# A change to a kernel

A Trainium2 kernel in Tile. Each change is traced through the code before it is run; then its result is given, and at the end why.

## The inputs

From the reference program:

~~~python
D_MODEL = 1024
BATCH = 1
SEQ = 1024
DEPTH = 2
GRID_W = 64
CTX_LEN = 256
HEAD_DIM = 64
GLA_HEADS = 4
NA_HEADS = 6
SWA_HEADS = 6
SWA_KV_HEADS = 2
GLA_W = GLA_HEADS * HEAD_DIM
NA_W = NA_HEADS * HEAD_DIM
SWA_W = SWA_HEADS * HEAD_DIM
SWA_KV_W = SWA_KV_HEADS * HEAD_DIM
MIX_WIDTH = GLA_W + NA_W + SWA_W
GLA_RANK = 16
GLA_TAU = 16.0
GLA_CHUNK = 64
NA_KH = 8
NA_KW = 16
NA_QW = 16
NA_CB = NA_KW + NA_QW
SWA_WINDOW = 128
SWA_BLOCK = 128
ROPE_THETA = 10000.0
NORM_EPS = 1e-6
D_FF = -(-8 * D_MODEL // (3 * 256)) * 256
IN_SPLITS = (GLA_W, GLA_W, GLA_W, GLA_W, GLA_RANK, GLA_RANK, NA_W, NA_W, NA_W, SWA_W, SWA_KV_W, SWA_KV_W)
IN_WIDTH = sum(IN_SPLITS)
kernel_name = 'hybrid_parallel_head_groups_dit'
_drawn_inputs = setup_inputs
def setup_inputs(seed: int = 0) -> dict:
    key = jax.random.key(seed)
    ks = jax.random.split(key, 24)
    f32 = jnp.float32
    D = D_MODEL
    def nrm(k, shape, s):
        return jax.random.normal(k, shape, f32) * s
    return {
        'x': nrm(ks[0], (BATCH, SEQ, D), 1.0),
        'c': nrm(ks[1], (BATCH, D), 1.0),
        'ctx': nrm(ks[2], (BATCH, CTX_LEN, D), 1.0),
        'c_ctx': nrm(ks[3], (D,), 1.0),
        'w_mod': nrm(ks[4], (DEPTH, D, 6 * D), 0.5 * D ** -0.5),
        'b_mod': nrm(ks[5], (DEPTH, 6 * D), 0.02),
        'norm_mix': 1.0 + nrm(ks[6], (DEPTH, D), 0.05),
        'norm_ffn': 1.0 + nrm(ks[7], (DEPTH, D), 0.05),
        'w_in': nrm(ks[8], (DEPTH, D, IN_WIDTH), D ** -0.5),
        'gla_wa2_f': nrm(ks[9], (DEPTH, GLA_RANK, GLA_W), GLA_RANK ** -0.5),
        'gla_ba_f': nrm(ks[10], (DEPTH, GLA_W), 0.5),
        'gla_wa2_b': nrm(ks[11], (DEPTH, GLA_RANK, GLA_W), GLA_RANK ** -0.5),
        'gla_ba_b': nrm(ks[12], (DEPTH, GLA_W), 0.5),
        'gla_norm': 1.0 + nrm(ks[13], (DEPTH, GLA_W), 0.05),
        'na_rpb': nrm(ks[14], (DEPTH, NA_HEADS, 2 * NA_KH - 1, 2 * NA_KW - 1), 0.1),
        'swa_sink': nrm(ks[15], (DEPTH, SWA_HEADS), 0.5),
        'w_out': nrm(ks[16], (DEPTH, MIX_WIDTH, D), MIX_WIDTH ** -0.5),
        'w_gate': nrm(ks[17], (DEPTH, D, D_FF), D ** -0.5),
        'w_up': nrm(ks[18], (DEPTH, D, D_FF), D ** -0.5),
        'w_down': nrm(ks[19], (DEPTH, D_FF, D), D_FF ** -0.5),
        'final_norm': 1.0 + nrm(ks[20], (D,), 0.05),
    }
def setup_inputs(seed=0):
    import zlib
    import numpy as np
    out = dict(_drawn_inputs(seed))
    spreads = {}
    factors = {'norm_mix': 3.772,
     'gla_wa2_f': 3.36,
     'gla_wa2_b': 3.295,
     'gla_norm': 7.884,
     'na_rpb': 8.0,
     'swa_sink': 8.0,
     'norm_ffn': 6.167}
    for name, (base, spread) in spreads.items():
        noise = np.random.default_rng([zlib.crc32(name.encode()), seed]).standard_normal(out[name].shape)
        drawn = base * np.exp(spread * noise) if base else spread * noise
        out[name] = jnp.asarray(drawn.astype(out[name].dtype))
    for name, factor in factors.items():
        out[name] = (out[name] * factor).astype(out[name].dtype)
    return out
~~~

## The kernel

This version passes the check below. Parts that the changes do not touch are left out, as marked.

~~~python
import math
from contextlib import ExitStack
import numpy as np
import concourse.bass as bass
import concourse.tile as tile
from concourse import mybir
from concourse.masks import make_identity
from concourse._compat import with_exitstack
F32 = mybir.dt.float32
F32R = mybir.dt.float32r
I32 = mybir.dt.int32
AF = mybir.ActivationFunctionType
ALU = mybir.AluOpType
AX = mybir.AxisListType
PSUM = bass.MemoryType.PSUM
DRAM = bass.MemoryType.DRAM
D = 1024
KD = 8
T = 1024
C = 256
N = T + C
DEPTH = 2
FF = 2816
NF = FF // 128
EPS = 1e-6
BIG = 1e30
B0, B1, BC = (0, 512), (512, 512), (1024, 256)
KR = (4, 16)
RP_H, RP_W = 23, 63
# ... lines 30 to 76 left out
def hybrid_layers(ctx: ExitStack, tc: tile.TileContext, A, K, out):
    nc = tc.nc
    V, S, G, PE, SY = nc.vector, nc.scalar, nc.gpsimd, nc.tensor, nc.sync
    cst = ctx.enter_context(tc.tile_pool(name="cst", bufs=1))
    big = ctx.enter_context(tc.tile_pool(name="big", bufs=1))
    wp = ctx.enter_context(tc.tile_pool(name="wp", bufs=1))
    wk = ctx.enter_context(tc.tile_pool(name="wk", bufs=1))
    sm = ctx.enter_context(tc.tile_pool(name="sm", bufs=8))
    ps = ctx.enter_context(tc.tile_pool(name="ps", bufs=1, space=PSUM))
    dr = ctx.enter_context(tc.tile_pool(name="dr", bufs=1, space=DRAM))
    uid = [0]
    def nm(s):
        uid[0] += 1
        return f"{s}_{uid[0]}"
    def t_h(s, dt=F32R):
        return big.tile([128, N], dt, tag="h", name=nm(s), bufs=16)
    def t_s(s, dt=F32):
        return big.tile([128, N], dt, tag="s5", name=nm(s), bufs=9)
    def t_w2(s, shape=(128, 512), dt=F32):
        return wk.tile(list(shape), dt, tag="w2", name=nm(s), bufs=6)
    def t_ev(s):
        return wk.tile([128, 512], F32, tag="ev", name=nm(s), bufs=2)
    def t_p(s):
        return wk.tile([128, 640], F32, tag="p5", name=nm(s), bufs=4)
    def p_a(s):
        return ps.tile([128, 512], F32, tag="pa", name=nm(s), bufs=2)
    def p_b(s):
        return ps.tile([128, 512], F32, tag="pb", name=nm(s), bufs=3)
    def p_c(s):
        return ps.tile([128, 512], F32, tag="pc", name=nm(s), bufs=3)
    turn = [0]
    def either(f, g, s):
        turn[0] ^= 1
        return (f if turn[0] else g)(s)
    def small(s, w=1):
        return sm.tile([128, w], F32, tag=f"s{w}", name=nm(s), bufs=7)
    ident = cst.tile([128, 128], F32, name="ident")
    make_identity(nc, ident)
    ones = cst.tile([128, 128], F32, name="ones")
    G.memset(ones, 1.0)
    mhalf = cst.tile([128, 40], F32, name="mhalf")
# ... lines 118 to 130 left out
    pv = cst.tile([128, 64], F32, name="pv")
    bmT = cst.tile([128, 96], F32, name="bmT")
    pp = p_b("pp")
    PE.transpose(pp[:, 0:128], rows, ident)
    PE.transpose(pp[:, 128:256], bmrows, ident)
    sT = cst.tile([128, KD, 32], F32, name="sT")
    G.memset(sT, 0.0)
# ... lines 138 to 140 left out
    swam = cst.tile([128, 384], F32, name="swam")
    bones = cst.tile([128, 2], F32, name="bones")
    tri = cst.tile([128, 2, 128], F32, name="tri")
    zsel = cst.tile([112, 2], F32, name="zsel")
    def load_constants():
        SY.dma_start(swam, K["swam"])
        SY.dma_start(bones, K["bones"])
        SY.dma_start(tri, K["tri"].rearrange("d p c -> p d c"))
        SY.dma_start(zsel, K["zsel"])
    modT = [cst.tile([128, 2, 48], F32, name=f"modT{l}") for l in range(DEPTH)]
    av = [cst.tile([128, 2, 2, 8], F32, name=f"av{l}") for l in range(DEPTH)]
    zs = [cst.tile([128, 112], F32, name=f"zs{i}") for i in range(2)]
# ... lines 153 to 156 left out
    fq = cst.tile([128, 40], F32, name="fq")
    wz = [None] * DEPTH
    nsink = [cst.tile([128, 6], F32, name=f"nsink{l}") for l in range(DEPTH)]
    qsc = cst.tile([128, 1], F32, name="qsc")
    G.memset(qsc[0:64], -0.125)
    G.memset(qsc[64:128], 1.0)
    xD = [dr.tile([128, KD, N], F32, name=f"xD{l}") for l in range(DEPTH)]
    yD = [[dr.tile([D, n], F32, name=f"yD{l}_{o}") for (o, n) in (B0, B1, BC)] for l in range(DEPTH)]
    vswD = [dr.tile([N, 128], F32, name=f"vswD{l}") for l in range(DEPTH)]
    vcD = [dr.tile([C, 384], F32, name=f"vcD{l}") for l in range(DEPTH)]
    vD = [dr.tile([T, 384], F32, name=f"vD{l}") for l in range(DEPTH)]
    naD = [[dr.tile([128, N], F32, name=f"naD{l}_{i}") for i in range(6)] for l in range(DEPTH)]
    swD = [[dr.tile([128, N], F32, name=f"swD{l}_{i}") for i in range(4)] for l in range(DEPTH)]
    sgD = [[dr.tile([128, N], F32, name=f"sgD{l}_{i}") for i in range(2)] for l in range(DEPTH)]
    laD = [[dr.tile([128, N], F32, name=f"laD{l}_{i}") for i in range(4)] for l in range(DEPTH)]
    rpD = [dr.tile([6, RP_H, RP_W], F32, name=f"rpD{l}") for l in range(DEPTH)]
    def t_raw(name, shape, dt=F32):
        return wp.tile(shape, dt, tag="wr", name=nm(name), bufs=2)
    def run(gen):
        for _ in gen:
            pass
    def merge(a, b, na, nb, drain=True):
        live = [True, True]
        while live[0] or (drain and live[1]):
            for i, (g, n) in enumerate(((a, na), (b, nb))):
                for _ in range(n):
                    if live[i]:
                        try:
                            r = next(g)
                        except StopIteration:
                            live[i] = False
                            break
                        yield r
    def seq(*gens):
        for g in gens:
            yield from g
    def split(raw, name, shape):
        h = wp.tile(shape, F32R, tag="wh", name=nm(name + "h"), bufs=4)
        S.activation(h, raw, AF.Copy)
        l = wp.tile(shape, F32R, tag="wl", name=nm(name + "l"), bufs=4)
        V.tensor_tensor(l, raw, h.bitcast(F32), ALU.subtract)
        return h, l
    def wcols(w, c0):
        r = t_raw("wr", [128, KD, 128])
        SY.dma_start(r, w[:, c0:c0 + 128].rearrange("(k p) f -> p k f", p=128))
        return split(r, "wc", [128, KD, 128])
    def wtok(w, pieces):
        width = sum(n for _, n in pieces)
        res = []
        for q in range(4):
            r = t_raw("wt", [128, 2, width])
            o = 0
            for c0, n in pieces:
                SY.dma_start(r[:, :, o:o + n],
                             w[256 * q:256 * q + 256, c0:c0 + n].rearrange("(k p) f -> p k f", p=128))
                o += n
            res.append(split(r, "wt", [128, 2, width]))
        return res
    def mod_vectors(l, w):
        for v in range(2):
            V.scalar_tensor_tensor(av[l][:, w, v], modT[l][:, v, 24 * w + 8:24 * w + 16], 1.0,
                                   pv[:, 16 + 16 * w + 8 * l:24 + 16 * w + 8 * l], ALU.add, ALU.mult)
    def modulation_first(l):
        acc = p_a("mod")
        for k in range(KD):
            ws = []
            for hf in range(2):
                r = t_h("wm", F32)
                (SY if hf else S).dma_start(r[:, 0:1024], A["w_mod"][l, k * 128:(k + 1) * 128,
                                                                     hf * 1024:hf * 1024 + 1024])
                ws.append(r)
            for j in range(4):
                PE.matmul(acc[32 * j:32 * j + 32, :], sT[:, k, :], ws[j // 2][:, (j % 2) * 512:(j % 2) * 512 + 512],
                          start=(k == 0), stop=(k == KD - 1), tile_position=(0, 32 * j))
        ev = t_w2("mev")
        V.tensor_copy(ev, acc)
        tp = p_a("modt")
        for i in range(4):
            PE.transpose(tp[:, i * 128:(i + 1) * 128], ev[:, i * 128:(i + 1) * 128], ident)
        for v in range(2):
            V.tensor_tensor(
                modT[l][:, v, 0:16].rearrange("p (j i) -> p j i", i=4),
                tp.rearrange("p (i j r) -> p j i r", i=4, r=32)[:, :, :, v],
                bmT[:, 48 * l:48 * l + 16].rearrange("p (j i) -> p j i", i=4),
                ALU.add)
        mod_vectors(l, 0)
    def modulation(l, u0, u1, alloc, bank):
        for u in range(u0, u1):
            mac = wk.tile([128, 128], F32, tag="mac", name=nm("mac"), bufs=1)
            for q in range(4):
# ... lines 247 to 251 left out
                for k in range(2):
                    for j in range(4):
                        PE.matmul(acc[32 * j:32 * j + 32, 0:128], sT[:, 2 * q + k, :], rv[:, k, 128 * j:128 * j + 128],
                                  start=(k == 0), stop=(k == 1), tile_position=(0, 32 * j))
                if q == 0:
                    V.tensor_copy(mac, acc[:, 0:128])
                else:
                    V.tensor_tensor(mac, mac, acc[:, 0:128], ALU.add)
                yield
            tp = bank("modt")
            PE.transpose(tp[:, 0:128], mac, ident)
            for v in range(2):
                V.tensor_tensor(modT[l][:, v, 4 * u:4 * u + 4],
                                tp[:, 0:128].rearrange("p (j r) -> p j r", r=32)[:, :, v],
                                bmT[:, 48 * l + 4 * u:48 * l + 4 * u + 4], ALU.add)
            if u == 3 or u == 9:
                mod_vectors(l, u // 6)
            yield
    def square_sums(x, blks):
        ss = {o: t_p("ss") for o, _ in blks}
        def add(k, blk):
            o, n = blk
            if k == 0:
                S.activation(ss[o][:, :n], x[0][:, o:o + n], AF.Square)
                return
            sq = t_w2("sq")
            S.activation(sq[:, :n], x[k][:, o:o + n], AF.Square)
            V.tensor_tensor(ss[o][:, :n], ss[o][:, :n], sq[:, :n], ALU.add)
        return ss, add
    def inverse_root(dst, src, scale, n):
        V.tensor_scalar(dst, src, scale, EPS, ALU.mult, ALU.add)
        G.tensor_tensor(dst, dst, mhalf[:, :n], ALU.pow)
    def token_rstd(ss, n):
        pb = p_b("ssb")
        for j in range(n // 128):
            PE.matmul(pb[:, j:j + 1], ss[:, 128 * j:128 * j + 128], ones[:, 0:1], start=True, stop=True)
        rq = small("rq", 8)
        inverse_root(rq[:, :n // 128], pb[:, :n // 128], 1.0 / D, n // 128)
        return rq
    def across(rq, n):
        bc = t_w2("rbc")
        V.tensor_copy(bc[:, :n].rearrange("p (j t) -> p j t", t=128),
                      rq[:, :n // 128].unsqueeze(2).to_broadcast([128, n // 128, 128]))
        pr = p_b("rsb")
        for j in range(n // 128):
            PE.transpose(pr[:, 128 * j:128 * j + 128], bc[:, 128 * j:128 * j + 128], ident)
        rs = t_w2("rs")
        S.activation(rs[:, :n], pr[:, :n], AF.Copy)
        return rs
    def modulate(l, which, t, k, hh, hl, blk):
        o, n = blk
        v = 1 if o == 1024 else 0
        a = av[l][:, which, v, k:k + 1]
        b = modT[l][:, v, 24 * which + k:24 * which + k + 1]
        S.activation(hh[k][:, o:o + n], t, AF.Identity, bias=b, scale=a)
        u = t_w2("u")
        V.tensor_scalar(u[:, :n], t, a, b, ALU.mult, ALU.add)
        V.tensor_tensor(hl[k][:, o:o + n], u[:, :n], hh[k][:, o:o + n].bitcast(F32), ALU.subtract)
    def block_rstd(ss, blk):
        with tc.high_priority(300):
            return across(token_rstd(ss[blk[0]], blk[1]), blk[1])
    def norm_block(l, which, x, rs, hh, hl, blk):
        o, n = blk
        for k in range(KD):
            t = t_w2("nt")
            (G if k % 2 else V).tensor_tensor(t[:, :n], x[k][:, o:o + n], rs[:, :n], ALU.mult)
            modulate(l, which, t[:, :n], k, hh, hl, blk)
            yield
    def proj_T(w, hh, hl, blk, pt):
        o, n = blk
        wh, wl = w
        for k in range(KD):
            for i, (a, b) in enumerate(((wh, hh), (wh, hl), (wl, hh))):
                PE.matmul(pt[:, :n], a[:, k, :], b[k][:, o:o + n],
                          start=(k == 0 and i == 0), stop=(k == KD - 1 and i == 2))
    def proj_tok(ws, hh, hl, t, pt, c0, n):
        for k in range(KD):
            wh, wl = ws[k // 2]
            for i, (a, b) in enumerate(((hh, wh), (hh, wl), (hl, wh))):
                PE.matmul(pt[:, :n], a[k][:, t * 128:(t + 1) * 128], b[:, k % 2, c0:c0 + n],
                          start=(k == 0 and i == 0), stop=(k == KD - 1 and i == 2))
    blkidx = {0: 0, 512: 1, 1024: 2}
    def rev(t, off, dims):
        return bass.AP(tensor=t.tensor, offset=t.offset + off, ap=[list(t.ap[0])] + dims)
    def prep(l):
        raw = t_raw("wzr", [112, 4, 128])
        G.memset(raw, 0.0)
        for d, (w2, b2) in enumerate((("gla_wa2_f", "gla_ba_f"), ("gla_wa2_b", "gla_ba_b"))):
            b = 56 * d
            rv = raw.rearrange("r (p d) c -> r d p c", d=2)
            for r in range(3):
                SY.dma_start(rv[b + 16 * r:b + 16 * r + 16, d], A[w2][l].rearrange("r (p c) -> r p c", c=128))
            for r in range(2):
                SY.dma_start(rv[b + 48 + r:b + 49 + r, d],
                             A[b2][l].rearrange("(o p c) -> o p c", o=1, c=128))
        rf = raw.rearrange("r a b -> r (a b)")
        wz[l] = cst.tile([112, 4, 128], F32R, tag="wz", name=nm("wz"))
        hi = t_w2("wzh", (112, 512), F32R)
        V.tensor_copy(hi, rf)
        lo = t_w2("wzl", (112, 512))
        V.tensor_tensor(lo, rf, hi.bitcast(F32), ALU.subtract)
        V.tensor_scalar(lo, lo, zsel[:, 1:2], None, ALU.mult)
        V.scalar_tensor_tensor(wz[l].rearrange("r a b -> r (a b)"), hi.bitcast(F32), zsel[:, 0:1], lo,
                               ALU.mult, ALU.add)
        SY.dma_start(nsink[l], A["swa_sink"][l:l + 1, :].broadcast_to([128, 6]))
        V.tensor_scalar(nsink[l], nsink[l], -1.0, None, ALU.mult)
        z = t_w2("rz", (6, RP_H * 21))
        G.memset(z, 0.0)
        zv = rpD[l].rearrange("h a b -> h (a b)").rearrange("h (t f) -> h t f", t=3)
        for i in range(3):
            SY.dma_start(zv[:, i], z)
        rb = t_w2("rb", (6, 465))
        SY.dma_start(rb, A["na_rpb"][l].rearrange("h a b -> h (a b)"))
        rv = t_w2("rv", (6, 465))
        V.tensor_scalar(rv, rev(rb, 464, [[-1, 465]]), -1.0, None, ALU.mult)
        SY.dma_start(rpD[l][:, 4:19, 16:47], rv.rearrange("h (a b) -> h a b", b=31))
    def gla(l, hh, hl, ctx_out, before):
        w_in = A["w_in"][l]
        vt = [t_s("gv"), t_s("gv")]
        zaT = t_s("zaT", F32R)
        blks = (BC, B0, B1)
        def vtile(t):
            return vt[t // 5][:, (t % 5) * 256:(t % 5) * 256 + 256]
        def gproj(items, put, with_ctx=True):
            w = [wcols(w_in, c0) for c0, _ in items]
            for blk in blks:
                for job in before.pop(blk[0], []):
                    job()
                for i, (c0, ctx_too) in enumerate(items):
                    if blk is BC and not (ctx_too or with_ctx):
                        continue
                    pt = either(p_a, p_c, "gp")
                    proj_T(w[i], hh, hl, blk, pt)
                    put(i, blk, pt)
                    yield
        kT, qT = [t_s("gk"), t_s("gk")], [t_s("gq"), t_s("gq")]
        dsts = [kT[0], qT[0], kT[1], qT[1]]
        def put_qk(i, blk, pt):
            o, n = blk
            S.activation(dsts[i][:, o:o + n], pt[:, :n], AF.Copy)
        def put_g(i, blk, pt):
            o, n = blk
            ev = t_ev("gg")
            S.activation(ev[:, :n], pt[:, :n], AF.Silu)
            SY.dma_start(sgD[l][i][:, o:o + n], ev[:, :n])
        run(gproj([(256, True), (0, False), (384, True), (128, False)], put_qk, ctx_out))
        run(gproj([(768, False), (896, False)], put_g, ctx_out))
        ws = wtok(w_in, ((512, 256), (1024, 32)))
        for o, n in blks:
            tp = p_b("zt")
            for j in range(n // 128):
                t = o // 128 + j
                pt = either(p_a, p_c, "gvp")
                proj_tok(ws, hh, hl, t, pt, 0, 288)
                S.activation(vtile(t), pt[:, 0:256], AF.Copy)
                z = zs[t % 2]
                zr = z.bitcast(F32R)[:, 0:112].rearrange("p (d c) -> p d c", d=2)
                z3 = z[:, 0:112].rearrange("p (d c) -> p d c", d=2)
                src = pt[:, 256:288].rearrange("p (d c) -> p d c", d=2)
                V.tensor_copy(zr[:, :, 0:16], src)
                V.tensor_copy(zr[:, :, 32:48], src)
                V.tensor_tensor(zr[:, :, 16:32], src, z3[:, :, 0:16], ALU.subtract)
                PE.transpose(tp[:112, j * 128:(j + 1) * 128], z[:, 0:112], ident)
            S.activation(zaT[:112, o:o + n], tp[:112, :n], AF.Copy)
            zps, las = [], []
            for i in range(4):
                zp = (p_b if i < 2 else p_c)("zp")
                for j in range(n // 128):
                    t = o // 128 + j
                    PE.matmul(zp[:, j * 128:(j + 1) * 128], zaT[:112, t * 128:(t + 1) * 128], wz[l][:, i, :],
                              start=True, stop=True)
                la = t_w2("la")
                S.activation(la[:, :n], zp[:, :n], AF.Abs)
                ins = S.activation(la[:, :n], la[:, :n], AF.Exp, scale=-1.0)
                zps.append(zp)
                las.append(la)
            for i in range(4):
                zp, la = zps[i], las[i]
                with tc.issue_after(ins.ins):
                    ins = S.activation(la[:, :n], la[:, :n], AF.Ln, bias=1.0)
                V.scalar_tensor_tensor(la[:, :n], zp[:, :n], 0.0, la[:, :n], ALU.min, ALU.subtract)
                SY.dma_start(laD[l][i][:, o:o + n], la[:, :n])
        oT = [t_s("go") for p in range(2)]
        def chain():
            state = [[None, None], [None, None]]
            for d, blk, visit in ((0, BC, 0), (1, BC, 1), (0, B0, 0), (1, B1, 0), (0, B1, 1), (1, B0, 1)):
                for p in range(2):
                    state[p][d] = yield from gla_block(l, p, d, blk, visit, qT[p], kT[p], oT[p], vtile,
                                                       state[p][d], ctx_out or blk is not BC)
        def finish():
            fb = blks if ctx_out else blks[1:]
            pb = p_b("gms")
            for p in range(2):
                for o, n in fb:
                    sq = t_w2("osq")
                    S.activation(sq[:, :n], oT[p][:, o:o + n], AF.Square)
                    for j in range(n // 128):
                        c = 2 * (10 * p + o // 128 + j)
                        PE.matmul(pb[:, c:c + 2], sq[:, 128 * j:128 * j + 128], bones, start=True, stop=True)
            for p in range(2):
                c0, c1 = 20 * p, 20 * p + (20 if ctx_out else 16)
                inverse_root(fq[:, c0:c1], pb[:, c0:c1], 1.0, c1 - c0)
            for p in range(2):
                gn = pv[:, 56 + 2 * l + p:57 + 2 * l + p]
                for o, n in fb:
                    nt, c = n // 128, 2 * (10 * p + o // 128)
                    sg = t_w2("sg")
                    SY.dma_start(sg[:, :n], sgD[l][p][:, o:o + n])
                    bc = t_w2("bc")
                    V.tensor_copy(bc[:, :n].rearrange("p (j c) -> p j c", c=64),
                                  fq[:, c:c + 2 * nt].unsqueeze(2).to_broadcast([128, 2 * nt, 64]))
                    tp = p_c("fqt")
                    for j in range(nt):
                        PE.transpose(tp[:, 128 * j:128 * j + 128], bc[:, 128 * j:128 * j + 128], ident)
                    ov = oT[p][:, o:o + n]
                    V.scalar_tensor_tensor(ov, ov, gn, tp[:, :n], ALU.mult, ALU.mult)
                    G.tensor_tensor(ov, ov, sg[:, :n], ALU.mult)
                    SY.dma_start(yD[l][blkidx[o]][128 * p:128 * p + 128, :], ov)
                    yield
        return chain, finish
    def gla_block(l, p, d, blk, visit, qT, kT, oT, vtile, st_in, full):
        o, n = blk
        nt, nch = n // 128, n // 64
        la = t_w2("lac")
        SY.dma_start(la[:, :n], laD[l][2 * p + d][:, o:o + n])
        bp = p_b("bp")
        for j in range(nt):
            PE.matmul(bp[:, j * 128:(j + 1) * 128], la[:, j * 128:(j + 1) * 128], tri[:, d, :], start=True, stop=True)
        bv = bp[:, :n].rearrange("p (a b) -> p a b", b=64)
        last = 63 if d == 0 else 0
        dec = small("dec", 8)
        S.activation(dec[:, :nch], bv[:, :, last], AF.Exp, scale=1.0 / 16)
        if full:
            qi, ki = t_w2("qi"), t_w2("ki")
            S.activation(qi[:, :n], bp[:, :n], AF.Exp, scale=1.0 / 16)
            V.tensor_tensor(qi[:, :n], qi[:, :n], qT[:, o:o + n], ALU.mult)
            S.activation(ki[:, :n], bp[:, :n], AF.Exp, scale=-1.0 / 16)
# ... lines 489 to 497 left out
        tp = p_b("ket")
# ... lines 499 to 503 left out
        def csv(c):
            return cs[c % 2][:, (c // 2) * 64:(c // 2) * 64 + 64]
# ... lines 506 to 514 left out
        sx = wk.tile([128, 7, 64], F32, tag="sx", name=nm("sx"), bufs=2)
        st_out = wk.tile([128, 64], F32, tag="gst", name=nm("gst"), bufs=6)
# ... lines 517 to 566 left out
    def swa_proj(l, hh, hl, ctx_out):
        w_in = A["w_in"][l]
        for g in range(2):
            ws = wtok(w_in, ((2208 + 192 * g, 192), (2592 + 64 * g, 64), (2720 + 64 * g, 64)))
            for o, n in (BC, B0, B1):
                sts = []
                for j in range(n // 128):
# ... lines 574 to 583 left out
                    if o < 1024:
                        m4 = tm[:, 0:256].rearrange("p (h a c) -> p h a c", a=2, c=32)
                        rt = wk.tile([128, 96], F32, tag="rt", name=nm("rt"), bufs=2)
# ... lines 587 to 600 left out
                for i in range(2):
# ... lines 602 to 609 left out
                    SY.dma_start(swD[l][2 * g + i][:, o:o + n], ev[:, :n])
    def nv_proj(l, hh, hl):
        w_in = A["w_in"][l]
        ws = wtok(w_in, ((1824, 384),))
        for t in range(10):
            pt = p_a("nvp")
            proj_tok(ws, hh, hl, t, pt, 0, 384)
            ev = t_ev("nvev")
            S.activation(ev[:, :384], pt[:, :384], AF.Copy)
            dst = vD[l][t * 128:(t + 1) * 128, :] if t < 8 else vcD[l][(t - 8) * 128:(t - 7) * 128, :]
            SY.dma_start(dst, ev[:, :384])
            yield
    def nqk_proj(l, hh, hl, ctx_out):
        w_in = A["w_in"][l]
        for p in range(3):
            for qk in range(2):
                w = wcols(w_in, 1056 + 384 * qk + 128 * p)
                for blk in (BC, B0, B1):
# ... lines 628 to 639 left out
                    yield
    def load_dup(src, r0, nn):
        r = t_s("raw")
        for i in range(2):
            SY.dma_start(r[64 * i:64 * i + 64, 0:nn], src[r0:r0 + 64, 0:nn])
        return r
    def make_q(src, r0, nn, alloc):
        r = load_dup(src, r0, nn)
        q = alloc("q", F32R)
        S.activation(q[:, 0:nn], r[:, 0:nn], AF.Copy)
        G.tensor_tensor(q[64:128, 0:nn], r[64:128, 0:nn], q[64:128, 0:nn].bitcast(F32), ALU.subtract)
        return q
    def make_k(src, r0, alloc):
        r = load_dup(src, r0, N)
        k1, k2 = alloc("k1", F32R), alloc("k2", F32R)
        S.activation(k1, r, AF.Copy)
        G.tensor_tensor(k2[0:64], r[0:64], k1[0:64].bitcast(F32), ALU.subtract)
        return k1, k2
    def qk(dst, q, k, qs, ks):
        PE.matmul(dst, qs(q), ks(k[0]), start=True, stop=False)
        PE.matmul(dst, qs(q)[0:64], ks(k[1])[0:64], start=False, stop=True)
    def softmax_pair(nl, emit_loc, emit_ctx, bias, nsk, rr):
        m = small("m", 2)
        sc = p_c("sc")
        pr = [t_p("P") if nsk is not None else wp.tile([128, 640], F32, tag=w, name=nm("P"), bufs=4)
# ... lines 665 to 676 left out
        for i in range(2):
            P = pr[i][:, 0:nl + 256]
# ... lines 679 to 686 left out
    flip = [0]
    def evac(dst, src):
        flip[0] ^= 1
        if flip[0]:
            V.tensor_copy(dst, src)
        else:
            S.activation(dst, src, AF.Copy)
    def pv_pair(pr, nck, vfun, op, bank):
        c = 0
        while c < nck:
# ... lines 697 to 712 left out
            c += w
    def normalised(op, rr, nt, grid=False):
        bc = t_w2("bc")
        n = 128 * nt
        V.tensor_copy(bc[:, :n].rearrange("p (j c) -> p j c", c=64),
                      rr[:, :2 * nt].unsqueeze(2).to_broadcast([128, 2 * nt, 64]))
        rt = p_b("rrt")
# ... lines 720 to 722 left out
        dst, num, den = ys[:, :n], op[:, :n], rt[:, :n]
# ... lines 724 to 729 left out
    def pipeline(tiles):
        before = None
        for scores, values in tiles:
            scores()
            if before:
                before()
            before = values
            yield
        before()
    def swa_mix(l, ctx_out):
# ... lines 740 to 742 left out
        ks = [make_k(swD[l][2 * g + 1], 64, t_s) for g in range(2)]
        def tile(pair, qs, nsk, b, i, jt, nt, box):
            lo, hi = (max(i - 1, 0), min(i + 2, 8)) if i < 8 else (0, 0)
            m0 = 128 * (lo - i + 1) if i < 8 else 0
            cks = list(range(lo, hi)) + [8, 9]
            nl = 128 * (hi - lo)
            def qsl(x):
                return x[:, i * 128:(i + 1) * 128]
            def scores():
                if jt == 0:
                    box["rr"] = small("rr", 8)
                box[jt] = softmax_pair(
                    nl,
                    lambda a, dst: qk(dst, qs[a], ks[pair[a][0]], qsl, lambda x: x[:, lo * 128:hi * 128]),
                    lambda a, dst: qk(dst, qs[a], ks[pair[a][0]], qsl, lambda x: x[:, T:N]),
                    lambda a: swam[:, m0:m0 + nl], nsk, box["rr"][:, 2 * jt:2 * jt + 2])
            def vf(a, c):
                o = cks[c] * 128 + 64 * pair[a][0]
                return vsw[:, o:o + 64]
            def values():
                if jt == 0:
                    box["op"] = p_b("swo")
                op = box["op"]
                pv_pair(box[jt], len(cks), vf, op[:, 128 * jt:128 * jt + 128], p_b)
                if jt == nt - 1:
                    ys = normalised(op, box["rr"], nt)
                    for a in range(2):
                        r0 = 640 + 64 * (3 * pair[a][0] + pair[a][1])
                        SY.dma_start(yD[l][b][r0:r0 + 64, :], ys[64 * a:64 * a + 64, :128 * nt])
            return scores, values
        def tiles():
            for pair in (((0, 0), (0, 1)), ((1, 0), (1, 1)), ((0, 2), (1, 2))):
                qs = [make_q(swD[l][2 * g + j // 2], 64 * (j % 2), nn, t_s) for g, j in pair]
                h0, h1 = [3 * g + j for g, j in pair]
                nsk = rev(nsink[l], h0, [[h1 - h0, 2]])
                for b, grp in enumerate(((0, 1, 2, 3), (4, 5, 6, 7), (8, 9))[:3 if ctx_out else 2]):
                    box = {}
                    for jt, i in enumerate(grp):
                        yield tile(pair, qs, nsk, b, i, jt, len(grp), box)
        return pipeline(tiles())
    CS = (0, 8, 24, 32)
    PAT = (0, 1, 1, 2)
    PCOL = (16, 8, 0)
    def na_mix(l, ctx_out):
        nn = N if ctx_out else T
        vctx = t_s("vctx")
        SY.dma_start(vctx[:, 0:768].rearrange("p (t e) -> p t e", e=384), vcD[l].rearrange("(t p) e -> p t e", p=128))
        def tile(p, qs, ks, half, n, nt, gms, vw, box):
            ctx_tile = half == 2
            def qsl(x):
                o = T + 128 * n if ctx_tile else (4 * half + n) * 128
                return x[:, o:o + 128]
            def ksl(x):
                return x[:, 0:T].rearrange("p (r c) -> p r c", c=64)[:, 4 * half:4 * half + 12, CS[n]:CS[n] + 32]
            def scores():
                if n == 0:
                    box["rr"] = small("rr", 8)
                box[n] = softmax_pair(
                    0 if ctx_tile else 384,
                    lambda j, dst: qk(dst, qs[j], ks[j], qsl, ksl),
                    lambda j, dst: qk(dst, qs[j], ks[j], qsl, lambda x: x[:, T:N]),
                    lambda j: gms[j][:, PAT[n] * 384:(PAT[n] + 1) * 384],
                    None, box["rr"][:, 2 * n:2 * n + 2])
            def vf(a, c):
                if c < 3 and not ctx_tile:
                    o = ((n % 2) * 4 + half + c) * 128 + 64 * a
                    return vw[n // 2][:, o:o + 64]
                o = (c if ctx_tile else c - 3) * 384 + 128 * p + 64 * a
                return vctx[:, o:o + 64]
            def values():
                if n == 0:
                    box["op"] = p_b("nao")
                op = box["op"]
                pv_pair(box[n], 2 if ctx_tile else 5, vf, op[:, n * 128:(n + 1) * 128],
                        p_a)
                if n == nt - 1:
                    ys = normalised(op, box["rr"], nt, not ctx_tile)
                    SY.dma_start(yD[l][half][256 + 128 * p:384 + 128 * p, :], ys[:, :128 * nt])
            return scores, values
        def tiles():
            for p in range(3):
# ... lines 824 to 826 left out
                for n in range(4):
                    for rg in range(4):
                        src = vD[l][rg * 256:(rg + 1) * 256, 128 * p:128 * p + 128]
                        src = src.rearrange("(r c) e -> r c e", c=64)[:, CS[n]:CS[n] + 32, :]
                        SY.dma_start(vw[n // 2][:, ((n % 2) * 4 + rg) * 128:((n % 2) * 4 + rg + 1) * 128], src)
                if ctx_out:
                    box = {}
# ... lines 834 to 836 left out
                for i in range(2):
                    gt = t_raw("gt", [128, 16, 48])
                    h = 2 * p + i
                    t = rpD[l]
                    for r in range(8):
                        src = bass.AP(tensor=t.tensor, offset=t.offset + h * RP_H * RP_W + r * RP_W,
                                      ap=[[1, 16], [RP_W, 16], [1, 48]])
                        SY.dma_start(gt[16 * r:16 * r + 16], src)
                    gts.append(gt)
                for half in range(2):
                    gms = []
                    for i in range(2):
                        gm = t_s("gm")
                        SY.dma_start(gm[:, 0:1152], K["nam"][half])
                        a0 = 4 - 4 * half
                        for pi in range(3):
                            v = gm[:, pi * 384:(pi + 1) * 384].rearrange("p (a b) -> p a b", b=32)
                            G.tensor_tensor(v, v, rev(gts[i], (15 - a0) * 48 + 47 - PCOL[pi], [[-48, 12], [-1, 32]]),
                                            ALU.add)
                        gms.append(gm)
                    box = {}
# ... lines 858 to 860 left out
    def out_proj(l, blks):
        yh, yl = [t_h("yh") for _ in range(KD)], [t_h("yl") for _ in range(KD)]
        x = [t_s("x") for _ in range(KD)]
        nn = N if len(blks) == 3 else T
        for k in range(KD):
            SY.dma_start(x[k][:, :nn], xD[l][:, k, :nn])
        ss, add = square_sums(x, blks)
        def part(grp):
            for o, n in grp:
                for k in range(KD):
                    r = t_w2("yr")
                    SY.dma_start(r[:, :n], yD[l][blkidx[o]][128 * k:128 * k + 128, :])
                    S.activation(yh[k][:, o:o + n], r[:, :n], AF.Copy)
                    V.tensor_tensor(yl[k][:, o:o + n], r[:, :n], yh[k][:, o:o + n].bitcast(F32), ALU.subtract)
            for m in range(KD):
                w = wcols(A["w_out"][l], 128 * m)
                for o, n in grp:
                    pt = either(p_a, p_c, "op")
                    proj_T(w, yh, yl, (o, n), pt)
                    v = 1 if o == 1024 else 0
                    V.scalar_tensor_tensor(x[m][:, o:o + n], pt[:, :n], modT[l][:, v, 16 + m:17 + m],
                                           x[m][:, o:o + n], ALU.mult, ALU.add)
                    add(m, (o, n))
                yield
        run(part(blks[:-1]))
        def norms():
            for blk in blks[:-1]:
                yield from norm_block(l, 1, x, block_rstd(ss, blk), yh, yl, blk)
        run(merge(part(blks[-1:]), norms(), 1, 2))
        rs = block_rstd(ss, blks[-1])
        return x, yh, yl, lambda: run(norm_block(l, 1, x, rs, yh, yl, blks[-1]))
    def ffn(l, x, hh, hl, blks):
        ss, add = square_sums(x, blks)
        for f in range(NF):
            wg = wcols(A["w_gate"][l], 128 * f)
            wu = wcols(A["w_up"][l], 128 * f)
            r = t_raw("wd", [128, D])
            SY.dma_start(r, A["w_down"][l, 128 * f:128 * f + 128, :])
            wd = split(r, "wd", [128, D])
            for o, n in blks:
                pg = p_a("pg")
                proj_T(wg, hh, hl, (o, n), pg)
                pu = p_a("pu")
                proj_T(wu, hh, hl, (o, n), pu)
                a = t_w2("a")
                S.activation(a[:, :n], pg[:, :n], AF.Silu)
                V.tensor_tensor(a[:, :n], a[:, :n], pu[:, :n], ALU.mult)
                ah, al = t_w2("ah", dt=F32R), t_w2("al", dt=F32R)
                S.activation(ah[:, :n], a[:, :n], AF.Copy)
                V.tensor_tensor(al[:, :n], a[:, :n], ah[:, :n].bitcast(F32), ALU.subtract)
                v = 1 if o == 1024 else 0
                for m in range(KD):
                    pd = either(p_b, p_c, "pd")
                    for i, (w, b) in enumerate(((wd[0], ah), (wd[0], al), (wd[1], ah))):
                        PE.matmul(pd[:, :n], w[:, m * 128:(m + 1) * 128], b[:, :n], start=(i == 0), stop=(i == 2))
                    V.scalar_tensor_tensor(x[m][:, o:o + n], pd[:, :n], modT[l][:, v, 40 + m:41 + m],
                                           x[m][:, o:o + n], ALU.mult, ALU.add)
                    if f == NF - 1:
                        add(m, (o, n))
                yield (f, (o, n), ss)
    def final_block(x, ss, blk):
        o, n = blk
        fr = token_rstd(ss[o], n)
        outs = [wp.tile([128, D], F32, tag=w, name=nm("fo"), bufs=b)
                for w, b in (("wr", 2), ("wr", 2), ("wh", 4), ("wl", 4))]
        for k in range(KD):
            t = t_w2("fx")
            S.activation(t, x[k][:, o:o + n], AF.Copy, scale=pv[:, 48 + k:49 + k])
            tp = either(p_b, p_c, "ft")
            for j in range(4):
                PE.transpose(tp[:, j * 128:(j + 1) * 128], t[:, j * 128:(j + 1) * 128], ident)
            for j in range(4):
                if j % 2:
                    S.activation(outs[j][:, k * 128:(k + 1) * 128], tp[:, j * 128:(j + 1) * 128], AF.Copy,
                                 scale=fr[:, j:j + 1])
                else:
                    V.tensor_scalar(outs[j][:, k * 128:(k + 1) * 128], tp[:, j * 128:(j + 1) * 128], fr[:, j:j + 1],
                                    None, ALU.mult)
        for j in range(4):
            SY.dma_start(out[0, o + 128 * j:o + 128 * j + 128, :], outs[j])
    x = [t_s("x") for _ in range(KD)]
    for o, n in (BC, B0, B1):
        raws = []
        nt = n // 128
        sq = small("xsq", 8)
        for j in range(nt):
            r = wp.tile([128, D], F32, tag="wh" if j % 2 == 0 else "wl", name=nm("xr"), bufs=4)
            t0 = o + j * 128
            src = A["x"][0, t0:t0 + 128, :] if o < T else A["ctx"][0, t0 - T:t0 - T + 128, :]
            (S if j % 2 else SY).dma_start(r, src)
            junk = t_raw("junk", [128, D])
            S.activation(junk, r, AF.Square, accum_out=sq[:, j:j + 1])
            raws.append(r)
        inverse_root(sq[:, :nt], sq[:, :nt], 1.0 / D, nt)
        rs = across(sq, n)
        for k in range(KD):
            tp = either(p_a, p_c, "xt")
            for j in range(nt):
                PE.transpose(tp[:, j * 128:(j + 1) * 128], raws[j][:, k * 128:(k + 1) * 128], ident)
            e = t_p("xe")
            S.activation(e[:, :n], tp[:, :n], AF.Copy)
            V.tensor_tensor(x[k][:, o:o + n], e[:, :n], rs[:, :n], ALU.mult)
            SY.dma_start(xD[0][:, k, o:o + n], e[:, :n])
    modulation_first(0)
    load_constants()
    for l in range(DEPTH):
        ctx_out = l < DEPTH - 1
        blks = (BC, B0, B1) if ctx_out else (B0, B1)
        if l == 0:
            hh, hl = [t_h("hh") for _ in range(KD)], [t_h("hl") for _ in range(KD)]
            def first_norm(blk):
                for k in range(KD):
                    modulate(0, 0, x[k][:, blk[0]:blk[0] + blk[1]], k, hh, hl, blk)
            before = {blk[0]: [lambda blk=blk: first_norm(blk)] for blk in (BC, B0, B1)}
        else:
            for k in range(KD):
                SY.dma_start(xD[l][:, k, :T], x[k][:, :T])
            before = {B1[0]: pending}
        prep(l)
        chain, finish = gla(l, hh, hl, ctx_out, before)
        rest = modulation(l, 4, 12, lambda: t_raw("wm", [128, 1024]), p_a) if l == 0 else iter(())
        proj = seq(swa_proj(l, hh, hl, ctx_out), nv_proj(l, hh, hl), nqk_proj(l, hh, hl, ctx_out))
        proj = merge(proj, rest, 2, 1)
        run(merge(chain(), proj, 1, 1, False))
        run(merge(seq(finish(), swa_mix(l, ctx_out)), proj, 1, 1))
        run(na_mix(l, ctx_out))
        x, hh, hl, last_norm = out_proj(l, blks)
        ahead = modulation(l + 1, 0, 12, lambda: t_s("wm")[:, 0:1024], p_c) if ctx_out else iter(())
        pending = []
        for step in merge(ffn(l, x, hh, hl, blks), ahead, 1, 1):
            if step is None:
                continue
            f, blk, ss = step
            if f == 0 and blk == blks[-2]:
                last_norm()
            if f == NF - 1 and not ctx_out:
                final_block(x, ss, blk)
            if f == NF - 1 and ctx_out:
                for job in pending:
                    job()
                rs = block_rstd(ss, blk)
                pending = [lambda m=l + 1, rs=rs, blk=blk: run(norm_block(m, 0, x, rs, hh, hl, blk))]
_INS = ['x', 'c', 'ctx', 'c_ctx', 'w_mod', 'b_mod', 'norm_mix', 'norm_ffn', 'w_in', 'gla_wa2_f', 'gla_ba_f',
        'gla_wa2_b', 'gla_ba_b', 'gla_norm', 'na_rpb', 'swa_sink', 'w_out', 'w_gate', 'w_up', 'w_down', 'final_norm']
_OUTS = [((1, 1024, 1024), 'float32')]
def kernel(**inputs):
    import numpy as _np
    import concourse.bacc as _bacc
    import concourse.tile as _tile
    from concourse import mybir as _mybir
    from concourse.bass_utils import run_bass_kernel_spmd as _run
    nc = _bacc.Bacc("TRN2", target_bir_lowering=False, num_devices=1)
    arrays, ins, consts = {}, {}, {}
    for name in _INS:
        a = _np.ascontiguousarray(inputs[name])
        arrays[f"in_{name}_dram"] = a
        ins[name] = nc.dram_tensor(f"in_{name}_dram", a.shape, _mybir.dt.from_np(a.dtype), kind="ExternalInput").ap()
    for name, a in host_constants().items():
        arrays[f"in_const_{name}_dram"] = a
        consts[name] = nc.dram_tensor(f"in_const_{name}_dram", a.shape, _mybir.dt.from_np(a.dtype),
                                      kind="ExternalInput").ap()
    outs = []
    for i, (shape, dtype) in enumerate(_OUTS):
        dt = _mybir.dt.from_np(_np.dtype(dtype))
        outs.append(nc.dram_tensor(f"out_{i}_dram", shape, dt, kind="ExternalOutput").ap())
    with _tile.TileContext(nc, schedule_with_timeline_sim=True) as tc:
# ... lines 1027 to 1031 left out
~~~

## The check

Each version is built for the chip and then run in the instruction-level simulator with its race detector on. The run must end, and the outputs must be finite and agree with the reference within bounds. A version can fail by a data race, a semaphore race, a deadlock, NaN or inf, wrong values, a read of memory that it has not written, or a refusal by the build. The simulator fills memory that was never written with NaN and refuses most reads of bytes that still belong to an earlier tile. Tile gives a tile its slot at its first write; tiles of one tag take their slots in the order in which the code first writes them, while other ready work may be reordered; a deadlock over slots is found when the kernel is built.

## Change 1, to the kernel above

~~~diff
--- before.py
+++ after.py
@@ -298,24 +298,29 @@
         rs = t_w2("rs")
         S.activation(rs[:, :n], pr[:, :n], AF.Copy)
         return rs
-    def modulate(l, which, t, k, hh, hl, blk):
+    def modulate(l, which, x, rs, k, hh, hl, blk, pool):
         o, n = blk
         v = 1 if o == 1024 else 0
         a = av[l][:, which, v, k:k + 1]
         b = modT[l][:, v, 24 * which + k:24 * which + k + 1]
-        S.activation(hh[k][:, o:o + n], t, AF.Identity, bias=b, scale=a)
-        u = t_w2("u")
-        V.tensor_scalar(u[:, :n], t, a, b, ALU.mult, ALU.add)
-        V.tensor_tensor(hl[k][:, o:o + n], u[:, :n], hh[k][:, o:o + n].bitcast(F32), ALU.subtract)
+        hi, lo = hh[k][:, o:o + n], hl[k][:, o:o + n]
+        t = t_w2("nt")[:, :n]
+        if pool:
+            G.tensor_tensor(t, x, rs, ALU.mult)
+            S.activation(hi, t, AF.Identity, bias=b, scale=a)
+            V.tensor_scalar(t, t, a, b, ALU.mult, ALU.add)
+            V.tensor_tensor(lo, t, hi.bitcast(F32), ALU.subtract)
+        else:
+            V.scalar_tensor_tensor(t, x, a, rs, ALU.mult, ALU.mult)
+            S.activation(hi, t, AF.Identity, bias=b)
+            V.scalar_tensor_tensor(lo, t, b, hi.bitcast(F32), ALU.add, ALU.subtract)
     def block_rstd(ss, blk):
         with tc.high_priority(300):
             return across(token_rstd(ss[blk[0]], blk[1]), blk[1])
     def norm_block(l, which, x, rs, hh, hl, blk):
         o, n = blk
         for k in range(KD):
-            t = t_w2("nt")
-            (G if k % 2 else V).tensor_tensor(t[:, :n], x[k][:, o:o + n], rs[:, :n], ALU.mult)
-            modulate(l, which, t[:, :n], k, hh, hl, blk)
+            modulate(l, which, x[k][:, o:o + n], rs[:, :n], k, hh, hl, blk, k % 2 == 1)
             yield
     def proj_T(w, hh, hl, blk, pt):
         o, n = blk
@@ -938,29 +943,34 @@
                                     None, ALU.mult)
         for j in range(4):
             SY.dma_start(out[0, o + 128 * j:o + 128 * j + 128, :], outs[j])
-    x = [t_s("x") for _ in range(KD)]
-    for o, n in (BC, B0, B1):
-        raws = []
+    def first_load(blk):
+        o, n = blk
         nt = n // 128
         sq = small("xsq", 8)
+        raws = []
         for j in range(nt):
             r = wp.tile([128, D], F32, tag="wh" if j % 2 == 0 else "wl", name=nm("xr"), bufs=4)
             t0 = o + j * 128
             src = A["x"][0, t0:t0 + 128, :] if o < T else A["ctx"][0, t0 - T:t0 - T + 128, :]
             (S if j % 2 else SY).dma_start(r, src)
-            junk = t_raw("junk", [128, D])
-            S.activation(junk, r, AF.Square, accum_out=sq[:, j:j + 1])
+            S.activation(t_s("junk")[:, :D], r, AF.Square, accum_out=sq[:, j:j + 1])
             raws.append(r)
         inverse_root(sq[:, :nt], sq[:, :nt], 1.0 / D, nt)
-        rs = across(sq, n)
-        for k in range(KD):
-            tp = either(p_a, p_c, "xt")
-            for j in range(nt):
-                PE.transpose(tp[:, j * 128:(j + 1) * 128], raws[j][:, k * 128:(k + 1) * 128], ident)
-            e = t_p("xe")
-            S.activation(e[:, :n], tp[:, :n], AF.Copy)
-            V.tensor_tensor(x[k][:, o:o + n], e[:, :n], rs[:, :n], ALU.mult)
-            SY.dma_start(xD[0][:, k, o:o + n], e[:, :n])
+        return raws, across(sq, n)
+    def first_turn(blk, raws, k, dst):
+        n = blk[1]
+        tp = either(p_a, p_c, "xt")
+        for j in range(n // 128):
+            PE.transpose(tp[:, j * 128:(j + 1) * 128], raws[j][:, k * 128:(k + 1) * 128], ident)
+        S.activation(dst, tp[:, :n], AF.Copy)
+        SY.dma_start(xD[0][:, k, blk[0]:blk[0] + n], dst)
+        return tp[:, :n]
+    ctx_raws, ctx_rs = first_load(BC)
+    ctx_x = [t_s("xc") for _ in range(2)]
+    def ctx_part(k):
+        return ctx_x[k // 4][:, (k % 4) * C:(k % 4 + 1) * C]
+    for k in range(KD):
+        first_turn(BC, ctx_raws, k, ctx_part(k))
     modulation_first(0)
     load_constants()
     for l in range(DEPTH):
@@ -968,10 +978,15 @@
         blks = (BC, B0, B1) if ctx_out else (B0, B1)
         if l == 0:
             hh, hl = [t_h("hh") for _ in range(KD)], [t_h("hl") for _ in range(KD)]
+            def first_context():
+                for k in range(KD):
+                    modulate(0, 0, ctx_part(k), ctx_rs[:, :C], k, hh, hl, BC, k % 2 == 1)
             def first_norm(blk):
+                raws, rs = first_load(blk)
                 for k in range(KD):
-                    modulate(0, 0, x[k][:, blk[0]:blk[0] + blk[1]], k, hh, hl, blk)
-            before = {blk[0]: [lambda blk=blk: first_norm(blk)] for blk in (BC, B0, B1)}
+                    xt = first_turn(blk, raws, k, t_p("xe")[:, :blk[1]])
+                    modulate(0, 0, xt, rs[:, :blk[1]], k, hh, hl, blk, False)
+            before = {BC[0]: [first_context], B0[0]: [lambda: first_norm(B0)], B1[0]: [lambda: first_norm(B1)]}
         else:
             for k in range(KD):
                 SY.dma_start(xD[l][:, k, :T], x[k][:, :T])
~~~

### Trace

1. The diff, hunk by hunk.
 - `modulate` now takes `x`, `rs` and `pool`, makes its own `nt` tile (tag w2, 6 slots), and drops the `u` tile. The non-pool path uses two `scalar_tensor_tensor` calls.
 - `norm_block` passes `x[k]` and `rs`, with `k % 2 == 1` as `pool`.
 - The input loop is split into `first_load(blk)` and `first_turn`. `first_load` uses tags wh/wl for raws, s5 for junk, s8 for xsq, and `across` in w2 and pb. `first_turn` uses pa/pc banks, a caller-given `dst`, and a store to `xD[0]`.
 - The context block is loaded at once, with its transposed x in two `xc` tiles of tag s5.
 - The `before` jobs of layer 0 are now `first_context` for BC and `first_norm(B0)`, `first_norm(B1)`. The latter two contain the loads.

2. Arithmetic of `modulate`. Pool path: t = x·rs, hi = a·t + b, t = a·t + b, lo = t − hi. That matches the old result. Non-pool path: t = (x·a)·rs, hi = t + b rounded to F32R, lo = (t + b) − hi. This is the same value up to fp32 rounding order. The in-place `V.tensor_scalar(t, t, ...)` follows the activation's read of `t`, and Tile orders that write after the read. `b` is a `[128, 1]` slice of `modT[l]`, usable as bias and as a pointer scalar. Values stay right.

3. Operand legality. Is a PSUM operand handed to GpSimd, which the Trainium skill's PSUM page forbids? `first_norm` passes `xt = tp[:, :n]` from PSUM with `pool` False, so VectorE reads it: one tensor input from PSUM, `rs` from SBUF, which the same page allows. `first_context` passes `ctx_part(k)`, which is SBUF, and `norm_block` passes SBUF x tiles. So G never meets PSUM. Closed.

4. PSUM sharing in `first_turn`: `S.activation(dst, tp...)` and later `V.scalar_tensor_tensor` both read `tp`, two engines on one bank. Tile serializes a same-bank pair of two engines within a tensor, so no collision. No bank is held across k, and pa/pc rotate normally.

5. Names and first writes. `x` is no longer created before layer 0. Layer 0 uses `x` only after `x, hh, hl, last_norm = out_proj(l, blks)`; the else branch that reads `x[k]` runs at l = 1. `xD[0]`: the BC columns are stored at the top, B0 and B1 columns inside the jobs, and `out_proj` reads `xD[l][:, k, :nn]` later. `ctx_part(k)`: k = 0 gives tile 0 columns 0:256, k = 3 gives 768:1024, k = 7 gives tile 1 columns 768:1024. All are inside 1280 and written by `first_turn` before `first_context`. `av[0][:, 0]` comes from `modulation_first(0)`, which calls `mod_vectors(0, 0)` before `gla`. Every read has a writer.

6. s5 slots (9). At the top: two junks, then two `xc`. In the first `gproj`: the `kT`/`qT` tiles, four of them, plus junks whose only accessor is the Square activation. `vt` and `zaT` are first written after these projections. The peak is 2 + 4 plus transient junks, which fits 9. w2 slots: `ctx_rs` stays held through `prep(0)`, whose tiles wzh, wzl, rz, rb, rv retire by themselves. Nothing there needs `ctx_rs` gone.

7. wh/wl slots, 4 each, 4096 bytes a partition for both `[128, D]` and `[128, KD, 128]`. Who takes them, in code order?
 - `first_load(BC)`: nt = 2, so j = 0 takes wh and j = 1 takes wl. These are released after the eight `first_turn(BC, ...)` transposes and the squares, which depend on nothing later.
 - `gla` calls `run(gproj([(256, True), (0, False), (384, True), (128, False)], put_qk, ctx_out))`. Its first line is `w = [wcols(w_in, c0) for c0, _ in items]`. Each `wcols` ends in `split(r, "wc", [128, KD, 128])`, which writes one wh and one wl tile. Four items give four wh and four wl tiles, so every slot of both tags is now held by `w[0]`..`w[3]`.

8. Can any of those four be released before the next wh tile is wanted? Trip BC: `before.pop(1024)` runs `first_context`, which takes no wh. Then `proj_T(w[i], hh, hl, BC, pt)` runs for i = 0..3, reading all four. That is not their last read.
 Trip B0: `for job in before.pop(blk[0], []): job()` runs `first_norm(B0)` before any B0 projection. Its `first_load(B0)` has nt = 4: j = 0 and 2 ask for wh, j = 1 and 3 for wl. At j = 0, the DMA `(S if j % 2 else SY).dma_start(r, src)` is the first write of a sixth wh tile (1 context raw, 4 weights, this one). The context raw's slot has already been consumed by the fourth weight, so this write must wait for a weight tile's release.

9. The release of `w[0]`'s wh tile depends on all its accessors, including `PE.matmul(pt[:, :n], a[:, k, :], b[k][:, o:o + n], ...)` for B0 and for B1. The B0 matmul reads `hh[k][:, 0:512]`. Those columns are written by `modulate(0, 0, xt, ...)`, whose `xt` is a transpose of `raws[j]`, the very tiles waiting for the slot. So raw(B0, j=0) waits for w[i].wh, w[i].wh waits for the B0 projection, the projection waits for hh B0, and hh B0 waits for raw(B0, j=0). Each of the four weights is read in trip B0, so each choice of slot closes the cycle. The wl tag has the same loop at j = 1.

10. Could reordering break it? The raw tile could go before the weights only if a different order of first writes were allowed. Tiles of one tag are first written in code order, and the weights are coded first. `high_priority` is not used here. Separate storage does not help either: both writers name pool `wp` with the same tags and `bufs=4`. Before the change the raws were all coded ahead of `gla`, so they never waited for held weights; moving them inside `gproj` creates the wait. The cycle holds on every schedule.

11. Remaining place: xsq has 7 s8 slots and short life. The changed calls in `norm_block` hold one w2 tile for each k instead of two, which lowers pressure. Omitted lines such as part of `modulation` are not involved in the cycle.

12. Weighing: arithmetic, PSUM operands, names and the s5 slots all close. The wh/wl cycle in the first `gproj` is certain and is met while the kernel is being scheduled, before any simulated value exists. The forecast is a deadlock over slots found at build.

Verdict before the run: it deadlocks (chance of passing: 3 in 100).

### Result

The version deadlocked.

~~~text
DeadlockException: Deadlock detected!
Tile rt_323_2022 (needed by I-2023, InstDMACopy from kernel.py::592) is waiting for a slot of tag 'rt' of pool 'wk' (bufs=2); all of that tag's slots are held by rt_296_1870, rt_306_1925.
Tile xr_96_538 (needed by I-539, InstDMACopy from kernel.py::955) is waiting for a slot of tag 'wh' of pool 'wp' (bufs=4); all of that tag's slots are held by wch_72_375, wch_75_381, wch_78_387, wch_81_393.
Tile xr_98_542 (needed by I-543, InstDMACopy from kernel.py::955) is waiting for a slot of tag 'wl' of pool 'wp' (bufs=4); all of that tag's slots are held by wcl_73_377, wcl_76_383, wcl_79_389, wcl_82_395.
Tile wt_193_1173 (needed by I-1174, InstDMACopy from kernel.py::210) is waiting for a slot of tag 'wr' of pool 'wp' (bufs=2); all of that tag's slots are held by wr_175_993, wr_178_999.
If the tiles on a line above must be live at the same time, raise bufs= for their tag or give some of them another tag.
  line 1041, in kernel: with _tile.TileContext(nc, schedule_with_timeline_sim=True) as tc:
~~~

## Trying a fix

Steps 7 to 9 of the trace found this. The message has `xr_96_538` waiting for `wh`, held by `wch_72_375` to `wch_81_393`, and `xr_98_542` for `wl`, held by `wcl_73_377` to `wcl_82_395`. The `B0` raws need a tag without waiting weights; `s5` has the room.

~~~diff
--- before.py
+++ after.py
@@ -950,5 +950,5 @@
         raws = []
         for j in range(nt):
-            r = wp.tile([128, D], F32, tag="wh" if j % 2 == 0 else "wl", name=nm("xr"), bufs=4)
+            r = t_s("xr")[:, :D]
             t0 = o + j * 128
             src = A["x"][0, t0:t0 + 128, :] if o < T else A["ctx"][0, t0 - T:t0 - T + 128, :]
~~~

The raws no longer wait for a weight, so `hh`, the projections and the weight releases can follow, and the `rt` and `wr` waits should clear as their consequences. The new risk is the `s5` count: once `first_context` frees both `xc` tiles, four `kT`/`qT` tiles, four raws and one junk make exactly 9. Each junk ends at its Square, and raws end at their transposes, so the exact fit holds without another cycle. Space is unchanged. A different fault hidden by the deadlock remains possible. Chance of passing: 88 in 100.

The patched version passed the check.

The pass confirms that moving every raw to `s5` cures the build deadlock with values in bounds; it was not run on a chip. The build, which finds slot deadlocks, also shows that the nine `s5` slots suffice. The pass does not prove any hunk of the change alone. The patch keeps the deferred loads, but leaves no spare `s5` slot while the four `kT`/`qT` tiles, the four `B0` raws and a junk are held. Giving `junk` back to `t_raw`, as before the change, would ease that count; that variant was not run.

## Why change 1 failed

A tile keeps its slot until all its accessors are done, and later tiles of its tag wait in code order. The rule comes from the description of Tile and from the message's list of holders. When every slot of the tag is held, at least one holder must therefore be able to finish without the newcomer. Here all four holders of each tag wait for it. Before the change the transposes of all raws were coded ahead of `gla`, so no weight tile stood before them in either tag.

On a chip. The build stops while the instructions are being ordered, so no program exists and nothing reaches a chip.

The trace in hindsight. The forecast was right. Steps 7 to 9 decided it: four held weight pairs, then raws requested inside `before.pop(blk[0], [])` while B0 and B1 reads remain. Step 8's "a sixth wh tile (1 context raw, 4 weights, this one)" counts correctly, and the `wh` and `wl` lines of the message match its j = 0 and j = 1.

Step 7's "every slot of both tags is now held" is confirmed by the four named holders of each. Step 6's "2 + 4 plus transient junks" describes the first `gproj` only and is not the peak of `s5`. Later in `gla` the two `vt` tiles, `zaT` and the two `oT` tiles join the four `kT`/`qT` tiles and can fill all nine slots, as they could before the change. In the patched version the raws join `s5`, and what makes room is that the `xc` tiles can be released without waiting for the B0 job. The deadlocked run tested no values; the patched version passed with the arithmetic of step 2 unchanged.

To carry over. When loads are moved into a job that runs in the middle of a loop, list the tiles of the same tag already held for later trips of that loop, and check whether they fill every slot of the tag. If they do, at least one of them must have a last reader that does not depend on the moved loads.
